# A change to a kernel

A Trainium2 kernel in raw Bass. Each change is traced through the code before it is run; then its result is given, and at the end why.

## The inputs

From the reference program:

~~~python
D_MODEL = 1024
BATCH = 1
SEQ = 512
DEPTH = 1
CHUNK = 64
CONV_W = D_MODEL
CONV_A_K = 3
LRU_W = D_MODEL
LRU_HEADS = 8
LRU_BW = LRU_W // LRU_HEADS
CONV_B_K = 4
LRU_C = 8.0
D_FF = 4 * D_MODEL
N_MOD = 6
N_IN = 3 * CONV_W + 2 * LRU_W + 2 * D_MODEL
EPS = 1e-6
SPLITS = (CONV_W, 2 * CONV_W, 3 * CONV_W, 3 * CONV_W + LRU_W,
          3 * CONV_W + 2 * LRU_W, 3 * CONV_W + 2 * LRU_W + D_MODEL)
kernel_name = "hybrid_shortconv_rglru_sandwich_adaln"
_drawn_inputs = setup_inputs
def setup_inputs(seed: int = 0) -> dict:
    key = jax.random.key(seed)
    ks = jax.random.split(key, 24)
    L, D = DEPTH, D_MODEL
    f32 = jnp.float32
    def nrm(k, shape, scale):
        return jax.random.normal(k, shape, f32) * scale
    u = jax.random.uniform(ks[15], (L, LRU_W), f32, 0.9, 0.999)
    return {
        "x": nrm(ks[0], (BATCH, SEQ, D), 1.0),
        "c": nrm(ks[1], (BATCH, D), 1.0),
        "w_mod": nrm(ks[2], (L, D, N_MOD * D), 0.5 * D ** -0.5),
        "b_mod": nrm(ks[3], (L, N_MOD * D), 0.02),
        "g_pre_mix": 1.0 + nrm(ks[4], (L, D), 0.02),
        "g_post_mix": 1.0 + nrm(ks[5], (L, D), 0.02),
        "w_in": nrm(ks[6], (L, D, N_IN), D ** -0.5),
        "conv_a_w": nrm(ks[7], (L, CONV_A_K, CONV_W), CONV_A_K ** -0.5),
        "conv_a_b": nrm(ks[8], (L, CONV_W), 0.02),
        "w_a_out": nrm(ks[9], (L, CONV_W, D), CONV_W ** -0.5),
        "conv_b_w": nrm(ks[10], (L, CONV_B_K, LRU_W), CONV_B_K ** -0.5),
        "conv_b_b": nrm(ks[11], (L, LRU_W), 0.02),
        "w_gate_r": nrm(ks[12], (L, LRU_HEADS, LRU_BW, LRU_BW), LRU_BW ** -0.5),
        "b_gate_r": nrm(ks[13], (L, LRU_W), 0.02),
        "w_gate_i": nrm(ks[14], (L, LRU_HEADS, LRU_BW, LRU_BW), LRU_BW ** -0.5),
        "b_gate_i": nrm(ks[16], (L, LRU_W), 0.02),
        "lru_lambda": jnp.log(u) - jnp.log1p(-u),
        "w_b_out": nrm(ks[17], (L, LRU_W, D), LRU_W ** -0.5),
        "w_o": nrm(ks[18], (L, D, D), D ** -0.5),
        "g_pre_mlp": 1.0 + nrm(ks[19], (L, D), 0.02),
        "g_post_mlp": 1.0 + nrm(ks[20], (L, D), 0.02),
        "w_mlp_up": nrm(ks[21], (L, D, D_FF), D ** -0.5),
        "w_mlp_down": nrm(ks[22], (L, D_FF, D), D_FF ** -0.5),
    }
def setup_inputs(seed=0):
    import zlib
    import numpy as np
    out = dict(_drawn_inputs(seed))
    spreads = {}
    factors = {'g_pre_mix': 5.911,
     'g_post_mix': 8.0,
     'conv_a_b': 64.0,
     'conv_b_b': 64.0,
     'b_gate_r': 200.0,
     'b_gate_i': 200.0,
     'g_pre_mlp': 28.139,
     'g_post_mlp': 104.964}
    for name, (base, spread) in spreads.items():
        noise = np.random.default_rng([zlib.crc32(name.encode()), seed]).standard_normal(out[name].shape)
        drawn = base * np.exp(spread * noise) if base else spread * noise
        out[name] = __import__('jax').numpy.asarray(drawn.astype(out[name].dtype))
    for name, factor in factors.items():
        out[name] = (out[name] * factor).astype(out[name].dtype)
    return out
~~~

## The kernel

This version passes the check below. Parts that the changes do not touch are left out, as marked.

~~~python
import concourse.bass as bass
from concourse import mybir
from contextlib import ExitStack
def hybrid_layer_kernel(nc, x, c, w_mod, b_mod, g_pre_mix, g_post_mix, w_in, conv_a_w, conv_a_b,
                        w_a_out, conv_b_w, conv_b_b, w_gate_r, b_gate_r, w_gate_i, b_gate_i,
                        lru_lambda, w_b_out, w_o, g_pre_mlp, g_post_mlp, w_mlp_up, w_mlp_down, out):
    f32 = mybir.dt.float32
    f32r = mybir.dt.float32r
    ALU = mybir.AluOpType
    ACT = mybir.ActivationFunctionType
    AX = mybir.AxisListType
    ds = bass.ds
    P = 128
    SEQ, D = x.shape[1], x.shape[2]
    NB = D // P
    TB = SEQ // P
    FB = w_mlp_up.shape[2] // P
    HALF = D // 2
    KA, KB = conv_a_w.shape[1], conv_b_w.shape[1]
    EPS = 1e-6
    LRU_C = 8.0
    RING = 4
    GROUPS = ((0, 1), (2, 3), (4, 5), (6, 7))
    PE_ROWS = 4
    N_FIRST, W0_RING = 6, 4
    U_GATE, U_BOUT, U_WO, U_UP = 4 * NB, 8 * NB, 9 * NB, 10 * NB
    NCONV = RING
    NPAIR = (FB - NCONV) // 2
    U_DOWN = U_UP + NCONV
    QUAD, TOK = NB // 2 * P, SEQ // 2
    PRODUCTS, SPLITS = 7, 4
    KHALF = FB // 2
    GROUP = 4
    DGROUPS = KHALF // GROUP
    CHUNKS = 2 * DGROUPS
# ... lines 36 to 42 left out
    w_sums = nc.dram_tensor("w_dn_sums", (4, CHUNKS, P, 2, HALF), f32, kind="Internal").ap()
    mod_row = nc.dram_tensor("mod_row", (1, 4 * D), f32, kind="Internal").ap()
    x_v = x[0].rearrange("(t p) d -> p t d", p=P)
    out_v = out[0].rearrange("(t p) d -> p t d", p=P)
    COL_B, COL_C, COL_V, COL_XB, COL_G, COL_UA, COL_UB = [j * D for j in range(7)]
    ctx = ExitStack()
    with ctx:
        def sem(name):
            return ctx.enter_context(nc.semaphore(name))
        def sb(name, shape, dt=f32):
            return ctx.enter_context(nc.sbuf_tensor(name, shape, dt))
# ... lines 54 to 63 left out
        stat = sb("stat", [P, 16])
# ... lines 65 to 67 left out
        KIB = 1024
        ROW = SEQ * 4
# ... lines 70 to 73 left out
        arena = ctx.enter_context(nc.sbuf_tensor("arena", [P, arena_bytes // 4], f32))
        O_XS, O_HT, O_YA, O_YB, O_RING, O_RAW, O_HM, O_MB, O_MR, O_GS = [
            base + KIB * k for k in (0, 16, 48, 80, 112, 144, 160, 176, 192, 200)]
        def at(name, shape, off, dt=f32):
            return nc.alloc_sbuf_tensor_at(name, shape, dt, offset=off)
        xs = at("xs", [P, TB, D], O_XS)
# ... lines 80 to 139 left out
        def sums21(n):
            return sums0[:, 0:2, :] if isinstance(n, int) and n == 0 else sums[:, 0:2, :]
        def sums34(n):
            return sums0[:, 2:4, :] if isinstance(n, int) and n == 0 else sums[:, 8:10, :]
        def sums13(n):
            return sums0[:, 1:3, :] if isinstance(n, int) and n == 0 else sums[:, 1:15:7, :]
# ... lines 146 to 158 left out
        ps = ctx.enter_context(nc.psum_tensor("ps", [P, 8, HALF], f32))
        B_R, B_I, B_T0, B_T1 = 4, 5, 6, 7
        C_GX, C_BS, C_BC, NEARLY = 0, NB, 2 * NB, 3 * NB
        C_GM, C_AB, C_BB, C_BR, C_BI, C_LAM, C_AW = [NEARLY + i * NB for i in range(7)]
        C_BW = C_AW + KA * NB
        NCOL = C_BW + KB * NB
# ... lines 165 to 211 left out
        out_done = sem("out_done")
# ... lines 213 to 283 left out
        y_sq = sem("y_sq")
        y_sqrt = sem("y_sqrt")
        y_gained = sem("y_gained")
# ... lines 287 to 307 left out
        prod_done = sem("prod_done")
# ... lines 309 to 320 left out
        hd_lo_ready = sem("hd_lo_ready")
        z_out = sem("z_out")
        raw_in = [raw_in0, raw_in1, raw_in2, raw_in3]
        xr_in = [xr_in0, xr_in1, xr_in2, xr_in3]
# ... lines 325 to 329 left out
        SP_STEPS = 16
        WO_ORDER = [0, 1, 2, RING, 3, RING + 1, RING + 2, RING + 3]
        WO_FRONT, WO_BACK = {RING: 0, RING + 1: 2, RING + 2: 3, RING + 3: RING + 2}, {RING: 1, RING + 1: RING, RING + 2: RING + 1}
        def wo_count(k):
            return split_count(U_WO) + WO_ORDER.index(k)
        def acc_count(g, m):
            return NB * g + m + 1 - PE_ROWS
        def col0_count(g):
            return sum(1 + len(ks) for ks in GROUPS[:g + 1])
        FIRST_BANK = ((0, 1, 2, 7), (3, 4, 5, 6))
        FIRST_DONE = ((1, 2, 3, 7), (4, 5, 6, 8))
        X_BANKS = 6
        X_LATE = {6: 4, 7: 5}
        FIRST_UNITS = ((0, 4, 0), (1, 0, 0), (2, 2, 0), (0, 5, 1), (1, 1, 1), (2, 3, 1))
        def bank(n, j):
            return FIRST_BANK[n][j] if isinstance(n, int) else j
        def done(n, j):
            return FIRST_DONE[n][j] if isinstance(n, int) else 4 * n + j + 1
        def gate_banks(n):
            return (1, 2) if isinstance(n, int) and n == 0 else (B_R, B_I)
        def split_count(u):
            return u - N_FIRST + 1
        def raw_count(u):
            return 16 * ((u - RING) // RING)
        def wait(eng, semaphore, count):
            if not isinstance(count, int) or count > 0:
                eng.wait_ge(semaphore, count)
        def mm3(dst, l_hi, l_lo, r_hi, r_lo, first, last, chained=False):
            nc.tensor.matmul(dst, l_hi, r_hi, start=first, stop=False, skip_group_check=chained)
            nc.tensor.matmul(dst, l_hi, r_lo, start=False, stop=False, skip_group_check=chained)
            return nc.tensor.matmul(dst, l_lo, r_hi, start=False, stop=last, skip_group_check=chained)
        OP_A11, OP_A12, OP_S2, OP_S1, OP_S3, OP_S4, OP_A22 = range(PRODUCTS)
        AFTER_P1, AFTER_P2, AFTER_P6, AFTER_P5, AFTER_P7, AFTER_P3, AFTER_P4 = range(1, PRODUCTS + 1)
        R1 = (4, 7)
        R2 = (5, 0)
        R3 = (6, 1)
        TX2, TX1, TX3, TX4 = range(4)
        D_A11, D_A12, D_S1, D_S2, D_S3, D_S4, D_A22 = range(PRODUCTS)
        DR1, DR3, DR2 = 2, 4, 6
        D_BANK = (DR1, DR3, DR2, DR1, DR1, DR2, DR1)
        D_END = DGROUPS * D_A22
        Z_ORDER = (2, 3, 0, 1)
        SUMS = (D_S1, D_S2, D_S3, D_S4)
        RAW_SLOTS = RING + CHUNKS
        RAW_Y = (2, 6, 0, 4, 1, 5, 3, 7)
        down_raw = [raw[:, j, :] for j in range(RING)] + [raw_y[:, j, :] for j in RAW_Y]
        down_raw_in = raw_in + rows_in[0:CHUNKS]
        def rows_before(b):
            return 16 * len(range(b, NB * len(GROUPS), M0_BUFS))
        def chunk_count(i):
            turn, slot = divmod(i, RAW_SLOTS)
            return 16 * turn + (raw_count(U_DOWN) if slot < RING else rows_before(slot - RING) + 16)
        def w_dn_part(upper, right, c):
            k = KHALF * upper + 2 * c
            return w_dn_v[:, k:k + 2, right * HALF:(right + 1) * HALF]
        DOWN_PART = {D_A11: (0, 0), D_A12: (1, 0), D_A22: (1, 1)}
        def chunk_rows(i):
            p, c = divmod(i, CHUNKS)
            return w_sums[SUMS.index(p), c] if p in SUMS else w_dn_part(*DOWN_PART[p], c)
        TREE = (P // 2, P // 4, P // 8, P // 16, P // 32, P // 64, P // 128)
        MOD_PARTS = ((0, 3 * D, 6), (3 * D, 4 * D, NB))
        def mod_count(i):
            return 16 * (1 + (i + 1) * (len(TREE) + 2))
        def sums_count(n):
            return 32 * n
        def sum_pieces():
            first = {D_S1: (0, 1), D_S3: (0, 0)}
            added = {D_S1: (1, 1), D_S2: (0, 0), D_S4: (1, 0), D_S3: (0, 1)}
            before = {D_S2: D_S1, D_S4: D_S2}
            for p in SUMS:
                for c in range(CHUNKS):
                    start = w_dn_part(*first[p], c) if p in first else w_sums[SUMS.index(before[p]), c]
                    yield w_sums[SUMS.index(p), c], start, w_dn_part(*added[p], c)
        def hid_part(upper, late, g):
            k = KHALF * upper + GROUP * g
            return hid[:, k:k + GROUP, late * TOK:(late + 1) * TOK]
        HD_PART = {D_A11: (0, 0), D_A12: (1, 0), D_S1: (0, 0), D_S2: (0, 0), D_S3: (0, 1), D_A22: (0, 0), D_S4: (1, 1)}
        HSUM_ORDER = (D_S1, D_S3, D_S2, D_A22)
        def wait_down(eng, p, tb):
            if tb == 0:
                eng.wait_ge(prod_done, PRODUCTS * NPAIR + p + 1)
            else:
                eng.wait_ge(unit_done, U_DOWN + CHUNKS * (p + 1))
        def hsum_count(p, g):
            return 4 + DGROUPS * HSUM_ORDER.index(p) + g + 1
        def copied_count(p, tb):
            return 2 * (D_A11, D_S1, D_S2).index(p) + tb + 1
        def summed_count(p, tb):
            return 2 * (D_S3, D_A12, D_S4).index(p) + tb + 1
        SUMMED_WITH = {D_S3: D_S1, D_A12: D_A11, D_S4: D_S2}
        def over_pairs(eng, step):
            step(0, 0, True)
            step(1, 1, True)
            with eng.Fori(1, NPAIR // 2 - 1) as q:
                step(2 * q, 0, True)
                step(2 * q + 1, 1, True)
            step(NPAIR - 2, 0, True)
            step(NPAIR - 1, 1, False)
        def load_vectors(eng, some, rows, base, semaphore):
            for off, vec in some:
                eng.dma_start(rows[off - base:off - base + vec.shape[0], :], vec).then_inc(semaphore, 16)
        block = ctx.enter_context(nc.Block())
        @block.sync
        def _(sp_eng):
            def load_unit(u, slot, src):
                wait(sp_eng, w_lo_ready, split_count(u - RING))
                sp_eng.sem_inc(loads_begun, 1)
                dst = raw[:, slot, :]
                if len(src.shape) == 3:
                    dst = dst.rearrange("p (k n) -> p k n", k=NB)
                sp_eng.dma_start(dst, src).then_inc(raw_in[slot], 16)
            def load_gates(n):
                wait(sp_eng, g_lo_ready, n)
                sp_eng.dma_start(graw[:, 0, :], w_gate_r[0, ds(n, 1)].rearrange("a p j -> p (a j)")).then_inc(graw_in, 16)
                sp_eng.dma_start(graw[:, 1, :], w_gate_i[0, ds(n, 1)].rearrange("a p j -> p (a j)")).then_inc(graw_in, 16)
            def load_mod0(g, m):
                r = NB * g + m
                if r >= M0_BUFS:
                    g0, m0 = divmod(r - M0_BUFS, NB)
                    if g0 == 0 and m0 < PE_ROWS:
                        sp_eng.wait_ge(mod0_rows, m0 + 1)
                    else:
                        sp_eng.wait_ge(mod0_acc, acc_count(g0, m0))
                k0 = GROUPS[g][0]
                src = w_mod_v[:, m, 0:2 * D].rearrange("p (a n) -> p a n", a=2)
                sp_eng.dma_start(mod0_raw[r % M0_BUFS][:, :, :], src[:, :, k0 * P:(k0 + 2) * P]).then_inc(rows_in[r % M0_BUFS], 16)
            def load_first_units(k):
                src = w_in_v[:, k, COL_C:COL_C + 3 * D].rearrange("p (j n) -> p j n", j=3)
                sp_eng.dma_start(raw0[:, k, :].rearrange("p (j n) -> p j n", j=3),
                                 src[:, :, 0:2 * P]).then_inc(raw0_in[k], 16)
            for t in range(TB):
                sp_eng.dma_start(xs[:, t, :], x_v[:, t, :]).then_inc(xr_in[t], 16)
            for m in range(NB):
                load_mod0(0, m)
# ... lines 464 to 474 left out
            def load_mix(n):
                for j, col in enumerate((COL_XB, COL_C, COL_V, COL_B)):
                    load_unit(4 * n + j, j, w_in_v[:, :, ds(col + n * P, P)])
                    if j == 0 and not isinstance(n, int):
                        load_gates(n - 1)
            load_mix(2)
            sp_eng.wait_ge(mod0_acc, acc_count(len(GROUPS) - 1, NB - 1))
            load_gates(0)
            load_gates(1)
# ... lines 484 to 487 left out
            b_cols = tuple((w_b_v, j * P) for j in range(RING))
            for j, (view, col) in enumerate(gate_cols):
                load_unit(U_GATE + j, j, view[:, :, ds(col, P)])
            def mod_and_next(n, nxt, nxt_cols):
                for j, (view, col) in enumerate(nxt_cols):
                    wait(sp_eng, mod_acc, 8 * n + 2 * j - 2)
                    sp_eng.sem_inc(loads_begun, 1)
                    sp_eng.dma_start(modraw[:, j % 2, :, :],
                                     w_mod_v[:, 2 * j:2 * j + 2, ds(2 * D + n * HALF, HALF)]).then_inc(modraw_in[j % 2], 16)
                    load_unit(U_GATE + 4 * n + 4 + j, j, view[:, :, ds(col + nxt * P, P)])
            mod_and_next(0, 1, gate_cols)
# ... lines 499 to 511 left out
            for t in range(TB):
                sp_eng.dma_start(xs[:, t, :], x_v[:, t, :]).then_inc(xr_in[t], 16)
            for j in range(NCONV):
                load_unit(U_UP + j, j, w_up_v[:, :, j * P:(j + 1) * P])
            def load_pair(n, b):
                if isinstance(n, int) and n < 2:
                    sp_eng.wait_ge(w_lo_ready, split_count(U_UP + 2 * b + 1))
                else:
                    sp_eng.wait_ge(wop_lo_ready, SPLITS * (n - 1))
                sp_eng.sem_inc(loads_begun, 1)
                lower, upper = slice(0, NB // 2), slice(NB // 2, NB)
                f1, f2 = NCONV * P + 2 * n * P, NCONV * P + 2 * n * P + P
                for i, (ks, col) in enumerate(((lower, f2), (upper, f2), (lower, f1), (upper, f1))):
                    sp_eng.dma_start(up_raw[:, b, i, :].rearrange("p (k n) -> p k n", k=NB // 2),
                                     w_up_v[:, ks, ds(col, P)]).then_inc(up_raw_in[b], 16)
            load_pair(0, 0)
            load_pair(1, 1)
            with sp_eng.Fori(1, NPAIR // 2) as q:
                load_pair(2 * q, 0)
                load_pair(2 * q + 1, 1)
            def load_chunk(i):
                if i >= RAW_SLOTS:
                    sp_eng.wait_ge(w_lo_ready, split_count(U_DOWN + i - RAW_SLOTS))
                slot = i % RAW_SLOTS
                sp_eng.dma_start(down_raw[slot].rearrange("p (k n) -> p k n", k=2), chunk_rows(i)).then_inc(down_raw_in[slot], 16)
            for j in range(RING):
                sp_eng.wait_ge(wop_lo_ready, SPLITS * (NPAIR - 1 + j // 2))
                sp_eng.sem_inc(loads_begun, 1)
                load_chunk(j)
            load_chunk(RING)
            load_chunk(RING + 1)
            for j, product in enumerate((AFTER_P1, AFTER_P2, AFTER_P3)):
                sp_eng.wait_ge(prod_done, PRODUCTS * (NPAIR - 1) + product)
                load_chunk(RING + 2 + 2 * j)
                load_chunk(RING + 3 + 2 * j)
            for i in range(RAW_SLOTS, CHUNKS * PRODUCTS):
                p, c = divmod(i, CHUNKS)
                if p in SUMS and c == 0:
                    sp_eng.wait_ge(sums_in, sums_count(CHUNKS * (SUMS.index(p) + 1)))
                load_chunk(i)
            for i, t in enumerate(Z_ORDER):
                for h in range(2):
                    sp_eng.wait_ge(z_out, 2 * i + h + 1)
                    sp_eng.dma_start(out_v[:, t, h * HALF:(h + 1) * HALF],
                                     xs[:, t, h * HALF:(h + 1) * HALF]).then_inc(out_done, 16)
            sp_eng.wait_ge(out_done, 16 * 2 * TB)
        @block.gpsimd
        def _(pool):
            nc.gpsimd.memset(ident[:, :], 0.0).then_inc(const_ready, 1)
            pool.wait_ge(const_ready, 1)
            nc.gpsimd.affine_select(out=ident[:, :], in_=ident[:, :], compare_op=ALU.not_equal, fill=1.0,
                                    base=0, pattern=[[-1, P]], channel_multiplier=1).then_inc(const_ready, 1)
            nc.gpsimd.memset(ones[:, :], 1.0).then_inc(const_ready, 1)
            nc.gpsimd.memset(eps_t[:, :], EPS).then_inc(const_ready, 1)
            def first_units_lo(k):
                pool.wait_ge(w0_hi_ready, k + 1)
                nc.gpsimd.tensor_tensor(w0_lo[:, k % W0_RING, :], raw0[:, k, :],
                                        w0_hi[:, k % W0_RING, :].bitcast(f32), ALU.subtract).then_inc(w0_lo_ready, 1)
            def input_lo(k):
                pool.wait_ge(h_hi, k + 1)
                nc.gpsimd.tensor_tensor(ht_lo[:, k, :], xnt[:, k, :], ht_hi[:, k, :].bitcast(f32), ALU.subtract).then_inc(h_lo, 1)
            first_units_lo(0)
            pool.wait_ge(h_lo, 1)
            input_lo(1)
            first_units_lo(1)
            for g in range(1, len(GROUPS)):
                k0, k1 = GROUPS[g]
                first_units_lo(k0)
                input_lo(k0)
                input_lo(k1)
                first_units_lo(k1)
            pool.wait_ge(mod0_sum, len(GROUPS))
            nc.gpsimd.memset(xbp[:, 0:KB - 1], 0.0).then_inc(const_ready, 1)
            nc.gpsimd.memset(cvp[:, 0:KA - 1], 0.0).then_inc(const_ready, 1)
            pieces = list(sum_pieces())
            def sum_piece(n):
                dst, start, more = pieces[n]
                wait(pool, sums_in, sums_count(n))
                pool.dma_start(dst, start).then_inc(sums_in, 16)
                pool.wait_ge(sums_in, sums_count(n) + 16)
                pool.dma_start(dst, more, accum_op=ALU.add).then_inc(sums_in, 16)
            for i in range(4):
                pool.wait_ge(unit_done, 4 * NB // 2 + 4 * i)
                nc.gpsimd.memset(modb[:, i * D:(i + 1) * D], 0.0).then_inc(zeromb_ready, 1)
            pool.wait_ge(zeromb_ready, 4)
            pool.dma_start(modb[0:1, :], b_mod[0:1, 2 * D:6 * D]).then_inc(pool_in0, 16)
            def mod_rows(i):
                first, end, blocks = MOD_PARTS[i]
                cs = slice(first, end)
                pool.wait_ge(mod_acc, 8 * blocks)
                done = 16 * (1 + i * (len(TREE) + 2))
                for half in TREE:
                    pool.dma_start(modb[0:half, cs], modb[half:2 * half, cs], accum_op=ALU.add,
                                   max_dma_last_dim=4 * D).then_inc(pool_in0, 16)
                    done += 16
                    pool.wait_ge(pool_in0, done)
                pool.dma_start(mod_row[0:1, cs], modb[0:1, cs]).then_inc(pool_in0, 16)
                pool.wait_ge(pool_in0, done + 16)
                pool.dma_start(modb[:, cs], mod_row[0:1, cs].to_broadcast([P, end - first])).then_inc(pool_in0, 16)
                pool.wait_ge(pool_in0, mod_count(i))
            MOD_AT = 11
            for n in range(0, len(pieces)):
                if n == MOD_AT:
                    mod_rows(0)
                    mod_rows(1)
                sum_piece(n)
        @block.scalar
        def _(act):
            A = nc.scalar.activation
            def split_hi(u, slot, u_free=None):
                if u_free is None:
                    u_free = 0 if isinstance(u, int) and u < N_FIRST + RING else u - RING + 1
                wait(act, unit_done, u_free)
                act.wait_ge(raw_in[slot], raw_count(u))
                A(w_hi[:, slot, :], raw[:, slot, :], ACT.Copy).then_inc(w_hi_ready, 1)
# ... lines 627 to 633 left out
            for t in range(TB):
                act.wait_ge(xr_in[t], 16)
                wait(act, x_sq, t)
                A(junk0[:, :], xs[:, t, :], ACT.Square, accum_out=stat[:, t:t + 1]).then_inc(x_sq, 1)
                act.wait_ge(x_sq, t + 1)
                A(stat[:, 4 + t:5 + t], stat[:, t:t + 1], ACT.Sqrt, scale=1.0 / D, bias=eps_t[:, 0:1]).then_inc(x_sqrt, 1)
            def first_units_hi(k):
                if k >= W0_RING:
                    act.wait_ge(kblock_done, k - W0_RING + 1)
                act.wait_ge(raw0_in[k], 16)
                A(w0_hi[:, k % W0_RING, :], raw0[:, k, :], ACT.Copy).then_inc(w0_hi_ready, 1)
            def modulate(k, g):
                act.wait_ge(col0_ready, col0_count(g))
                A(xnt[:, k, :], ps[:, k, :] if g == 0 else xnt[:, k, :], ACT.Identity, scale=s_mix[:, k:k + 1],
                  bias=mcol[:, k:k + 1]).then_inc(h_f32, 1)
                act.wait_ge(h_f32, k + 1)
                A(ht_hi[:, k, :], xnt[:, k, :], ACT.Copy).then_inc(h_hi, 1)
# ... lines 651 to 674 left out
            def split_gates(n):
                wait(act, gates_done, n)
                act.wait_ge(graw_in, 32 * (n + 1))
                A(g_hi[:, :, :], graw[:, :, :], ACT.Copy).then_inc(g_hi_ready, 1)
            def recurrence(n):
                act.wait_ge(gates_done, n + 1)
                bank_r, bank_i = gate_banks(n)
                A(r_t[:, :], ps[:, bank_r, :], ACT.Sigmoid, bias=cols[:, ds(C_BR + n, 1)]).then_inc(r_ready, 1)
                A(i_t[:, :], ps[:, bank_i, :], ACT.Sigmoid, bias=cols[:, ds(C_BI + n, 1)]).then_inc(i_ready, 1)
                act.wait_ge(r_ready, n + 1)
                A(t_t[:, :], r_t[:, :], ACT.Tanh, scale=k_pos[:, ds(n, 1)]).then_inc(t_ready, 1)
                A(a_t[:, :], r_t[:, :], ACT.Exp, scale=k_neg[:, ds(n, 1)]).then_inc(a_ready, 1)
                act.wait_ge(a_ready, n + 1)
                A(q_t[:, :], a_t[:, :], ACT.Square).then_inc(q_ready, 1)
            def recurrence_root(n):
                act.wait_ge(q2_ready, n + 1)
                A(q_t[:, :], q_t[:, :], ACT.Sqrt).then_inc(mult_ready, 1)
# ... lines 692 to 757 left out
            def w_o_hi(k):
                j = k % RING
                if k >= RING:
                    act.wait_ge(unit_done, U_BOUT + k + 1)
                act.wait_ge(raw_in[j], raw_count(U_WO + k))
                A((wo2_hi if k < RING else w_hi)[:, j, :], raw[:, j, :], ACT.Copy).then_inc(w_hi_ready, 1)
# ... lines 764 to 773 left out
            def y_squares(t):
# ... lines 775 to 778 left out
                for h in range(2):
                    A(junk[:, h * HALF:(h + 1) * HALF], ps[:, 2 * (t % 2) + h, :], ACT.Square,
                      accum_out=ysum[:, 2 * t + h:2 * t + h + 1]).then_inc(y_sq, 1)
                    if h == 0:
                        act.wait_ge(y_sq, 3 * t + 1)
                        A(ysum[:, 2 * TB + t:2 * TB + t + 1], ysum[:, 2 * t:2 * t + 1], ACT.Identity, scale=1.0 / D,
                          bias=eps_t[:, 0:1]).then_inc(y_sq, 1)
                act.wait_ge(y_sq, 3 * t + 3)
                A(stat[:, 12:13], ysum[:, 2 * t + 1:2 * t + 2], ACT.Sqrt, scale=1.0 / D,
                  bias=ysum[:, 2 * TB + t:2 * TB + t + 1]).then_inc(y_sqrt, 1)
            def up_split_hi(j):
                split_hi(U_UP + j, j, U_WO + j + 1)
            for t in range(TB):
# ... lines 792 to 796 left out
                act.wait_ge(x1_ready, t + 1)
                A(junk[:, :], xs[:, t, :], ACT.Square, accum_out=stat[:, t:t + 1]).then_inc(x1_sq, 1)
                act.wait_ge(x1_sq, t + 1)
                A(stat[:, 13:14], stat[:, t:t + 1], ACT.Sqrt, scale=1.0 / D, bias=eps_t[:, 0:1]).then_inc(x1_sqrt, 1)
                if t == TB - 2:
                    up_split_hi(1)
# ... lines 803 to 808 left out
                for k in range(NB // 2):
                    A(h2f[t // 2][:, k, t % 2 * P:(t % 2 + 1) * P], ps[:, B_R + 2 * (t % 2), k * P:(k + 1) * P], ACT.Identity,
                      scale=s_mlp[:, k:k + 1], bias=mcol[:, NB + k:NB + k + 1]).then_inc(h2_f32, 1)
                for part, semaphore in enumerate((h2_f32, h2_f32_dve)):
                    act.wait_ge(semaphore, NB // 2 * (t + 1))
                    ks = slice(part * NB // 2, (part + 1) * NB // 2)
                    cs = slice(t % 2 * P, (t % 2 + 1) * P)
                    A(h2_hi[:, t // 2, ks, cs], h2f[t // 2][:, ks, cs], ACT.Copy).then_inc(h2_hi_ready, 1)
            def conv_hidden(j):
                act.wait_ge(unit_done, U_UP + j + 1)
                wait(act, hid_ready, j - 1)
                A(relu_t[:, j % 2, :], ps[:, j, :], ACT.Relu).then_inc(relu_ready, 1)
                act.wait_ge(relu_ready, j + 1)
                A(hid[:, j, :], relu_t[:, j % 2, :], ACT.Square).then_inc(hid_ready, 1)
            def tx_split_hi(i, count):
                act.wait_ge(tx_f32, count)
                A(tx_hi[i][:, :, :].rearrange("p k n -> p (k n)"), tx[:, i, :], ACT.Copy).then_inc(tx_hi_ready, 1)
            def op_hi_a1(n, b):
                act.wait_ge(up_raw_in[b], 64 * (n // 2 + 1) if isinstance(n, int) else 32 * (n - b + 2))
                A(wop_hi[:, OP_A11:OP_A12 + 1, :], up_raw[:, b, 2:4, :], ACT.Copy).then_inc(wop_hi_ready, 1)
            def op_hi_s21(n):
                act.wait_ge(sums_ready, 3 * n + 2)
                A(wop_hi[:, OP_S2:OP_S1 + 1, :], sums21(n), ACT.Copy).then_inc(wop_hi_ready, 1)
            def op_hi_s34(n):
                act.wait_ge(sums_ready, 3 * n + 3)
                A(wop_hi[:, OP_S3:OP_S4 + 1, :], sums34(n), ACT.Copy).then_inc(wop_hi_ready, 1)
            def op_hi_a22(n, b):
                A(wop_hi[:, OP_A22, :], up_raw[:, b, 1, :], ACT.Copy).then_inc(wop_hi_ready, 1)
            def hidden_f1(n):
                act.wait_ge(c12_ready, n + 1)
                A(cf[:, 0, :], cf[:, 0, :], ACT.Relu).then_inc(cf1_relu, 1)
                act.wait_ge(cf1_relu, n + 1)
                A(hid[:, ds(NCONV + 2 * n, 1), :], cf[:, 0:1, :], ACT.Square).then_inc(hid_ready, 1)
# ... lines 842 to 855 left out
            def down_hi(i):
                if i < RING:
                    act.wait_ge(prod_done, PRODUCTS * (NPAIR - 1) + (AFTER_P2, AFTER_P5, AFTER_P3, AFTER_P4)[i])
                else:
                    act.wait_ge(unit_done, U_DOWN + i - RING + 1)
                act.wait_ge(down_raw_in[i % RAW_SLOTS], chunk_count(i))
                A(w_hi[:, i % RING, :], down_raw[i % RAW_SLOTS], ACT.Copy).then_inc(w_hi_ready, 1)
            def down_copy(dst, p, tb):
                wait_down(act, p, tb)
                A(dst[:, tb, :], ps[:, D_BANK[p] + tb, :], ACT.Copy).then_inc(d_copied, 1)
            def hidden_f2_relu(n, b):
                act.wait_ge(prod_done, PRODUCTS * n + AFTER_P4)
                wait(act, hid_ready, NCONV + 2 * n)
                A(cf[:, 1, 0:TOK], ps[:, R1[b], 0:TOK], ACT.Relu, scale=-1.0).then_inc(cf2_relu, 1)
                act.wait_ge(c22_ready, n + 1)
                A(cf[:, 1, TOK:SEQ], c22_sb[:, :], ACT.Relu, scale=-1.0).then_inc(cf2_relu, 1)
            def hidden_f2(n):
                act.wait_ge(cf2_relu, 2 * n + 2)
                A(hid[:, ds(NCONV + 2 * n + 1, 1), :], cf[:, 1:2, :], ACT.Square).then_inc(hid_ready, 1)
# ... lines 875 to 928 left out
            def z_square(t, h, src):
                A(junk2[:, h * HALF:(h + 1) * HALF], src, ACT.Square,
                  accum_out=zsum[:, 2 * t + h:2 * t + h + 1]).then_inc(y_sq, 1)
            def z_first(t, h, src, count):
                z_square(t, h, src)
                act.wait_ge(y_sq, 3 * TB + count)
                A(zsum[:, 2 * TB + t:2 * TB + t + 1], zsum[:, 2 * t + h:2 * t + h + 1], ACT.Identity, scale=1.0 / D,
                  bias=eps_t[:, 0:1]).then_inc(y_sq, 1)
            def z_second(t, h, src, count):
                z_square(t, h, src)
                act.wait_ge(y_sq, 3 * TB + count)
                A(stat[:, 12 + t:13 + t], zsum[:, 2 * t + h:2 * t + h + 1], ACT.Sqrt, scale=1.0 / D,
                  bias=zsum[:, 2 * TB + t:2 * TB + t + 1]).then_inc(y_sqrt, 1)
            for a in range(2, DGROUPS * PRODUCTS):
# ... lines 943 to 949 left out
                if a == DGROUPS * D_A12 + 2:
                    for tb in range(2):
                        down_copy(d_p1, D_A11, tb)
                    act.wait_ge(gm_ready, 2)
                    A(modb[:, 3 * D + HALF:4 * D], modb[:, 3 * D + HALF:4 * D], ACT.Identity, scale=-1.0).then_inc(gm_ready, 1)
                if a == DGROUPS * D_S2 + 2:
                    for tb in range(2):
# ... lines 957 to 969 left out
            for t in range(2):
                wait_down(act, D_A22, t)
                z_second(t, 1, ps[:, DR1 + t, :], 10 + t + 1)
        @block.vector
        def _(dve):
            V = nc.vector
            def f(t):
                return t.bitcast(f32)
            def split_lo(u, slot):
                dve.wait_ge(w_hi_ready, split_count(u))
                V.tensor_tensor(w_lo[:, slot, :], raw[:, slot, :], f(w_hi[:, slot, :]), ALU.subtract).then_inc(w_lo_ready, 1)
# ... lines 981 to 1022 left out
            def modulation_columns(g):
                dve.wait_ge(mod0_sum, g + 1)
                k0, k1 = GROUPS[g][0], GROUPS[g][-1] + 1
                V.tensor_tensor(mcol[:, k0:k1], ps[:, B_T1, k0:k1], cols[:, C_BS + k0:C_BS + k1], ALU.add).then_inc(col0_ready, 1)
                for k in GROUPS[g]:
                    V.scalar_tensor_tensor(s_mix[:, k:k + 1], ps[:, B_T1, NB + k:NB + k + 1], cols[:, C_BC + k:C_BC + k + 1],
                                           cols[:, C_GX + k:C_GX + k + 1], ALU.add, ALU.mult).then_inc(col0_ready, 1)
# ... lines 1030 to 1033 left out
            for t in range(TB):
                dve.wait_ge(x_sqrt, t + 1)
                V.reciprocal(stat[:, 8 + t:9 + t], stat[:, 4 + t:5 + t]).then_inc(x_rstd, 1)
                dve.wait_ge(x_rstd, t + 1)
                V.tensor_scalar(xs[:, t, :], xs[:, t, :], stat[:, 8 + t:9 + t], None, ALU.mult).then_inc(x_norm, 1)
            accumulate(0, range(PE_ROWS, NB))
            dve.wait_ge(x_tr, X_BANKS)
# ... lines 1041 to 1062 left out
            def diagonal_product(src, count):
                wait(dve, diag_step, 2 * count)
                V.tensor_tensor(picked, src.rearrange("p (b j) -> p b j", j=P),
                                ident[:, None, :].to_broadcast([P, HALF // P, P]), ALU.mult).then_inc(diag_step, 1)
            def diagonal_sum(dst, count):
                dve.wait_ge(diag_step, 2 * count + 1)
                V.tensor_reduce(dst, picked, AX.X, ALU.add).then_inc(diag_step, 1)
            def recurrence_gates(n):
                dve.wait_ge(i_ready, n + 1)
                V.tensor_tensor(i_t[:, :], i_t[:, :], xc[:, :], ALU.mult).then_inc(ix_ready, 1)
                dve.wait_ge(q_ready, n + 1)
                V.scalar_tensor_tensor(q_t[:, :], q_t[:, :], 1.0, t_t[:, :], ALU.add, ALU.mult).then_inc(q2_ready, 1)
            def recurrence_scan(n):
                dve.wait_ge(mult_ready, n + 1)
                dve.wait_ge(ix_ready, n + 1)
                V.tensor_tensor(i_t[:, :], i_t[:, :], q_t[:, :], ALU.mult).then_inc(bx_ready, 1)
                dve.wait_ge(bx_ready, n + 1)
                V.tensor_tensor_scan(hm[:, ds(n, 1), :].rearrange("p a n -> p (a n)"), a_t[:, :], i_t[:, :], 0.0, ALU.mult, ALU.add).then_inc(scan_ready, 1)
# ... lines 1081 to 1132 left out
                def mod_chunk(j):
                    dve.wait_ge(modraw_in[j % 2], 16 * (2 * n + j // 2 + 1))
                    for a in range(2):
                        wait(dve, mod_acc, 8 * n + 2 * j + a)
                        V.scalar_tensor_tensor(modb[:, ds(n * HALF, HALF)], modraw[:, j % 2, a, :],
                                               c_act[:, 2 * j + a:2 * j + a + 1], modb[:, ds(n * HALF, HALF)],
                                               ALU.mult, ALU.add).then_inc(mod_acc, 1)
# ... lines 1140 to 1158 left out
            def w_o_lo(k):
                j = k % RING
                dve.wait_ge(w_hi_ready, wo_count(k))
                hi, lo = (wo2_hi, wo2_lo) if k < RING else (w_hi, w_lo)
                V.tensor_tensor(lo[:, j, :], raw[:, j, :], f(hi[:, j, :]), ALU.subtract).then_inc(w_lo_ready, 1)
            DIAGONALS = range(2, 2 + RING)
# ... lines 1165 to 1190 left out
            def sum_13(n, b):
                dve.wait_ge(up_raw_in[b], 64 * (n // 2 + 1) if isinstance(n, int) else 32 * (n - b + 2))
                V.tensor_tensor(sums13(n), up_raw[:, b, 1:3, :],
                                up_raw[:, b, 0:1, :].to_broadcast([P, 2, QUAD]), ALU.add).then_inc(sums_ready, 1)
            def sum_2(n, b):
                dve.wait_ge(sums_ready, 3 * n + 1)
                V.tensor_tensor(sums21(n)[:, 0, :], sums21(n)[:, 1, :], up_raw[:, b, 2, :], ALU.add).then_inc(sums_ready, 1)
            def sum_4(n, b):
                dve.wait_ge(sums_ready, 3 * n + 2)
                V.tensor_tensor(sums34(n)[:, 1, :], sums21(n)[:, 0, :], up_raw[:, b, 3, :], ALU.add).then_inc(sums_ready, 1)
# ... lines 1201 to 1203 left out
            for t in range(TB):
# ... lines 1205 to 1207 left out
                for h in range(2):
                    dve.wait_ge(y_sq, 3 * t + 2 * h + 1)
                    V.tensor_tensor(y1[:, h * HALF:(h + 1) * HALF], ps[:, 2 * (t % 2) + h, :],
                                    modb[:, h * HALF:(h + 1) * HALF], ALU.mult).then_inc(y_gained, 1)
                dve.wait_ge(y_sqrt, t + 1)
                V.reciprocal(stat[:, 14:15], stat[:, 12:13]).then_inc(y_rstd, 1)
                dve.wait_ge(y_rstd, t + 1)
                dve.wait_ge(y_gained, 2 * t + 2)
                dve.wait_ge(xr_in[t], 32)
                V.scalar_tensor_tensor(xs[:, t, :], y1[:, :], stat[:, 14:15], xs[:, t, :], ALU.mult, ALU.add).then_inc(x1_ready, 1)
                if t == TB - 2:
                    split_lo(U_UP, 0)
                if t == TB - 1:
                    split_lo(U_UP + 3, 3)
                dve.wait_ge(x1_sqrt, t + 1)
                V.reciprocal(stat[:, 15:16], stat[:, 13:14]).then_inc(x1_rstd, 1)
                dve.wait_ge(x1_rstd, t + 1)
                wait(dve, xn2_tr, t)
                V.tensor_scalar(xn2[:, :], xs[:, t, :], stat[:, 15:16], None, ALU.mult).then_inc(xn2_ready, 1)
                if t == TB - 2:
                    split_lo(U_UP + 1, 1)
# ... lines 1229 to 1246 left out
            def tx_split_lo(i, count):
                dve.wait_ge(tx_hi_ready, count)
                V.tensor_tensor(tx_lo[i][:, :, :].rearrange("p k n -> p (k n)"), tx[:, i, :],
                                f(tx_hi[i][:, :, :]).rearrange("p k n -> p (k n)"), ALU.subtract).then_inc(tx_lo_ready, 1)
            def op_lo_a1(n, b):
                dve.wait_ge(wop_hi_ready, SPLITS * n + 1)
                V.tensor_tensor(wop_lo[:, OP_A11:OP_A12 + 1, :], up_raw[:, b, 2:4, :], f(wop_hi[:, OP_A11:OP_A12 + 1, :]),
                                ALU.subtract).then_inc(wop_lo_ready, 1)
            def op_lo_s21(n):
                dve.wait_ge(wop_hi_ready, SPLITS * n + 2)
                V.tensor_tensor(wop_lo[:, OP_S2:OP_S1 + 1, :], sums21(n), f(wop_hi[:, OP_S2:OP_S1 + 1, :]),
                                ALU.subtract).then_inc(wop_lo_ready, 1)
            def op_lo_s34(n):
                dve.wait_ge(wop_hi_ready, SPLITS * n + 3)
                V.tensor_tensor(wop_lo[:, OP_S3:OP_S4 + 1, :], sums34(n), f(wop_hi[:, OP_S3:OP_S4 + 1, :]),
                                ALU.subtract).then_inc(wop_lo_ready, 1)
            def op_lo_a22(n, b):
                dve.wait_ge(wop_hi_ready, SPLITS * n + 4)
                V.tensor_tensor(wop_lo[:, OP_A22, :], up_raw[:, b, 1, :], f(wop_hi[:, OP_A22, :]),
                                ALU.subtract).then_inc(wop_lo_ready, 1)
# ... lines 1267 to 1295 left out
            def split_lo_down(i):
                dve.wait_ge(w_hi_ready, split_count(U_DOWN + i))
                V.tensor_tensor(w_lo[:, i % RING, :], down_raw[i % RAW_SLOTS], f(w_hi[:, i % RING, :]), ALU.subtract).then_inc(w_lo_ready, 1)
            def hidden_lo(a):
                p, g = divmod(a, DGROUPS)
                dve.wait_ge(hd_hi_ready, a + 1)
                V.tensor_tensor(hd_lo[:, a % 2, :, :], hid_part(*HD_PART[p], g), f(hd_hi[:, a % 2, :, :]),
                                ALU.subtract).then_inc(hd_lo_ready, 1)
# ... lines 1304 to 1318 left out
            dve.wait_ge(tx_f32, 1)
            V.tensor_tensor(tx[:, TX3, :], b22, b12, ALU.subtract).then_inc(tx_f32, 1)
            V.scalar_tensor_tensor(tx[:, TX2, :], tx[:, TX1, :], -1.0, b22, ALU.mult, ALU.subtract).then_inc(tx_f32, 1)
            dve.wait_ge(tx_f32, 3)
            V.scalar_tensor_tensor(tx[:, TX4, :], tx[:, TX2, :], -1.0, b21, ALU.mult, ALU.subtract).then_inc(tx_f32, 1)
            tx_split_lo(TX1, 1)
            tx_split_lo(TX2, 2)
            op_lo_a1(0, 0)
            op_lo_s21(0)
            tx_split_lo(TX3, 3)
            tx_split_lo(TX4, 4)
            over_pairs(dve, pair)
            split_lo_down(1)
            hidden_lo(1)
            hidden_sum(D_A11, 0)
            split_lo_down(2)
            split_lo_down(3)
            hidden_sum(D_A11, 1)
            def down_add(dst, p, tb):
                wait_down(dve, p, tb)
                dve.wait_ge(d_copied, copied_count(SUMMED_WITH[p], tb))
                V.tensor_tensor(dst[:, tb, :], dst[:, tb, :], ps[:, D_BANK[p] + tb, :], ALU.add).then_inc(d_summed, 1)
            def z_half(t, h):
                if t < 2:
                    return d_p1[:, t, :] if h == 0 else y2[:, t, HALF:D]
                return (d_u2 if h == 0 else d_p5)[:, t - 2, :]
            def z_gain(t, h, src, squared):
                dve.wait_ge(y_sq, 3 * TB + squared)
                V.tensor_tensor(z_half(t, h), src, modb[:, 3 * D + h * HALF:3 * D + (h + 1) * HALF],
                                ALU.mult).then_inc(y_gained, 1)
            def z_rows(t, gained):
                dve.wait_ge(y_sqrt, TB + Z_ORDER.index(t) + 1)
                V.reciprocal(stat[:, t:t + 1], stat[:, 12 + t:13 + t]).then_inc(y_rstd, 1)
                dve.wait_ge(y_rstd, TB + Z_ORDER.index(t) + 1)
                dve.wait_ge(y_gained, 2 * TB + gained)
                for h in range(2):
                    cs = slice(h * HALF, (h + 1) * HALF)
                    V.scalar_tensor_tensor(xs[:, t, cs], z_half(t, h), stat[:, t:t + 1], xs[:, t, cs],
                                           ALU.mult, ALU.add).then_inc(z_out, 1)
            for a in range(2, DGROUPS * PRODUCTS):
                p, g = divmod(a, DGROUPS)
                hidden_lo(a)
                split_lo_down(2 * a)
                split_lo_down(2 * a + 1)
                if p <= D_S2:
                    hidden_sum(p, g)
                if a == DGROUPS * D_S4 + 1:
                    for tb in range(2):
                        down_add(d_p5, D_S3, tb)
                if a == DGROUPS * D_S4 + 2:
                    for tb in range(2):
                        down_add(d_p1, D_A12, tb)
                if a == D_END:
                    dve.wait_ge(gm_ready, 3)
                    for t in range(2, TB):
                        z_gain(t, 1, d_p5[:, t - 2, :], 2 * (t - 2) + 1)
                if a == D_END + 1:
                    for tb in range(2):
                        down_add(d_u2, D_S4, tb)
                    z_gain(0, 0, d_p1[:, 0, :], 5)
                if a == D_END + 2:
                    for t in range(2, TB):
                        z_gain(t, 0, d_u2[:, t - 2, :], 8 + t - 1)
                    z_gain(1, 0, d_p1[:, 1, :], 7)
            for t in range(2, TB):
                z_rows(t, 3 + t - 1)
            for t in range(2):
                z_gain(t, 1, ps[:, DR1 + t, :], 10 + t + 1)
                z_rows(t, 7 + t)
        @block.tensor
        def _(pe):
            def column_unit(u, slot, r_hi, r_lo, bank):
                pe.wait_ge(w_lo_ready, split_count(u))
                for k in range(NB):
                    last = mm3(ps[:, bank, :], w_hi[:, slot, k * P:(k + 1) * P], w_lo[:, slot, k * P:(k + 1) * P],
                               r_hi[:, k, :], r_lo[:, k, :], k == 0, k == NB - 1)
                last.then_inc(unit_done, 1)
            pe.wait_ge(c_in, 16)
            pe.wait_ge(const_ready, 2)
            nc.tensor.transpose(ps[:, B_T0, 0:NB], crows[:, :], ident[0:NB, 0:NB]).then_inc(c_sum, 1)
            def unread(count, dst):
                for _ in range(count):
                    nc.tensor.transpose(dst, ident[:, :], ident[:, :])
            def mod0_direct(blocks):
                for m in blocks:
                    pe.wait_ge(rows_in[m], 16)
                    for a in range(2):
                        for k in GROUPS[0]:
                            last = nc.tensor.matmul(ps[:, B_T1, a * NB + k:a * NB + k + 1],
                                                    mod0_raw[m][:, a, k * P:(k + 1) * P], c_act[:, m:m + 1],
                                                    start=m + a + k == 0, stop=False, skip_group_check=True)
                    last.then_inc(mod0_rows, 1)
            def mod0_columns(g):
                pe.wait_ge(mod0_acc, acc_count(g, NB - 1))
                if g == 1:
                    pe.wait_ge(vec_in, 16 * len(vectors))
                    nc.tensor.transpose(ps[:, B_T1, P:P + NCOL - NEARLY], vrows[0:NCOL - NEARLY, :],
                                        ident[0:NCOL - NEARLY, 0:NCOL - NEARLY])
                for k in GROUPS[g]:
                    for a in range(2):
                        last = nc.tensor.matmul(ps[:, B_T1, a * NB + k:a * NB + k + 1], mod0[:, a, k * P:(k + 1) * P],
                                                ones[:, 0:1], start=g > 0, stop=True, skip_group_check=True)
                last.then_inc(mod0_sum, 1)
            last_tokens = ps[:, X_BANKS - 1, (TB - 1) * P:]
            unread(9, last_tokens)
            pe.wait_ge(early_in, 16 * len(early))
            pe.wait_ge(cact, 1)
            nc.tensor.transpose(ps[:, B_T0, P:P + NEARLY], erows[:, :], ident[0:NEARLY, 0:NEARLY]).then_inc(cols_sum, 1)
            unread(10, last_tokens)
            for t in range(TB):
                pe.wait_ge(x_norm, t + 1)
                for k in range(X_BANKS):
                    last = nc.tensor.transpose(ps[:, k, t * P:(t + 1) * P], xs[:, t, k * P:(k + 1) * P], ident[:, :])
                    if t == TB - 1:
                        last.then_inc(x_tr, 1)
# ... lines 1434 to 1440 left out
            for k, late in X_LATE.items():
                pe.wait_ge(xnt_ready, late - 3)
                for t in range(TB):
                    last = nc.tensor.transpose(ps[:, late, t * P:(t + 1) * P], xs[:, t, k * P:(k + 1) * P], ident[:, :])
                    if t == TB - 1:
                        last.then_inc(x_tr, 1)
            pe.wait_ge(xnt_ready, 3)
            unread(12, ps[:, 2, 0:P])
            COLUMNS_AT = {(1, 1): 1, (3, 1): 2, (5, 1): 3}
            for k in range(NB):
# ... lines 1451 to 1466 left out
                if k < W0_RING:
                    last.then_inc(kblock_done, 1)
            pe.wait_ge(col0_ready, col0_count(len(GROUPS) - 1))
            column_unit(N_FIRST, 2, ht_hi, ht_lo, bank(0, 3))
            def gates(n):
# ... lines 1472 to 1483 left out
            def mix(n):
                pe.wait_ge(xc_tap, n)
                column_unit(4 * n, 0, ht_hi, ht_lo, 0)
                gates(n - 1)
                pe.wait_ge(c_copied, n)
                column_unit(4 * n + 1, 1, ht_hi, ht_lo, 1)
                pe.wait_ge(cv_ready, n)
                column_unit(4 * n + 2, 2, ht_hi, ht_lo, 2)
                pe.wait_ge(ya_f32, n)
                column_unit(4 * n + 3, 3, ht_hi, ht_lo, 3)
# ... lines 1494 to 1506 left out
            def gate(n, bank_sems, before, after_g):
                u = U_GATE + 4 * n
                pe.wait_ge(bank_sems[0], n + before)
                column_unit(u, 0, ht_hi, ht_lo, 0)
                after_g()
                pe.wait_ge(bank_sems[1], n + before)
                column_unit(u + 1, 1, ht_hi, ht_lo, 1)
                pe.wait_ge(bank_sems[2], n + before)
                pe.wait_ge(ya_lo_ready, NB)
                column_unit(u + 2, 2, ya_hi, ya_lo, 2)
                pe.wait_ge(bank_sems[3], n + before)
                column_unit(u + 3, 3, ht_hi, ht_lo, 3)
# ... lines 1519 to 1529 left out
            TR_AFTER = 5
            def transposes(t):
                pe.wait_ge(xn2_ready, t + 1)
                if t >= 2:
                    pe.wait_ge(h2_f32, NB // 2 * (t - 1))
                    pe.wait_ge(h2_f32_dve, NB // 2 * (t - 1))
                for k in range(NB):
                    last = nc.tensor.transpose(ps[:, B_R + k // 4 + 2 * (t % 2), (k % 4) * P:(k % 4 + 1) * P],
                                               xn2[:, k * P:(k + 1) * P], ident[:, :])
                last.then_inc(xn2_tr, 1)
# ... lines 1540 to 1581 left out
            def product(op, x_hi, x_lo, bank, opens, closes):
                for k in range(NB // 2):
                    cs = slice(k * P, (k + 1) * P)
                    last = mm3(ps[:, bank, 0:TOK], wop_hi[:, op, cs], wop_lo[:, op, cs], x_hi[:, k, :], x_lo[:, k, :],
                               opens and k == 0, closes and k == NB // 2 - 1, True)
                last.then_inc(prod_done, 1)
# ... lines 1588 to 1619 left out
            def down(a, tb, ks):
                p, g = divmod(a, DGROUPS)
                for k in ks:
                    i = 2 * a + k // 2
                    if k % 2 == 0:
                        pe.wait_ge(w_lo_ready, split_count(U_DOWN + i))
                    cs = slice(k % 2 * HALF, (k % 2 + 1) * HALF)
                    mm = mm3(ps[:, D_BANK[p] + tb, :], hd_hi[:, a % 2, k, tb * P:(tb + 1) * P],
                             hd_lo[:, a % 2, k, tb * P:(tb + 1) * P], w_hi[:, i % RING, cs], w_lo[:, i % RING, cs],
                             p in (D_A11, D_A12, D_S1) and g + k == 0, g == DGROUPS - 1 and k == GROUP - 1, True)
                return mm
            DOWN_AFTER = {D_S2: (d_copied, copied_count(D_A11, 0)), D_S3: (d_copied, copied_count(D_S2, 0)),
# ... lines 1632 to 1653 left out
_INS = ['x', 'c', 'w_mod', 'b_mod', 'g_pre_mix', 'g_post_mix', 'w_in', 'conv_a_w', 'conv_a_b',
        'w_a_out', 'conv_b_w', 'conv_b_b', 'w_gate_r', 'b_gate_r', 'w_gate_i', 'b_gate_i',
        'lru_lambda', 'w_b_out', 'w_o', 'g_pre_mlp', 'g_post_mlp', 'w_mlp_up', 'w_mlp_down']
_OUTS = [((1, 512, 1024), 'float32')]
def kernel(**inputs):
# ... lines 1659 to 1664 left out
    for name in _INS:
        a = _np.ascontiguousarray(inputs[name])
        arrays[f"in_{name}_dram"] = a
        args.append(nc.dram_tensor(f"in_{name}_dram", a.shape, _mybir.dt.from_np(a.dtype), kind="ExternalInput").ap())
    for i, (shape, dtype) in enumerate(_OUTS):
        dt = _mybir.dt.from_np(_np.dtype(dtype))
        args.append(nc.dram_tensor(f"out_{i}_dram", shape, dt, kind="ExternalOutput").ap())
# ... lines 1672 to 1675 left out
~~~

## The check

Each version is built for the chip and then run in the instruction-level simulator with its race detector on. The run must end, and the outputs must be finite and agree with the reference within bounds. A version can fail by a data race, a semaphore race, a deadlock, NaN or inf, wrong values, a read of memory that it has not written, or a refusal by the build. The simulator fills memory that was never written with NaN and refuses most reads of bytes that still belong to an earlier tile.

## Change 1, to the kernel above

~~~diff
--- before.py
+++ after.py
@@ -369,6 +369,9 @@
         D_BANK = (DR1, DR3, DR2, DR1, DR1, DR2, DR1)
         D_END = DGROUPS * D_A22
         Z_ORDER = (2, 3, 0, 1)
+        HALVES = ((0, 0, HALF), (1, 0, HALF))
+        Z_PIECES = {2: HALVES, 3: HALVES, 0: HALVES, 1: ((0, 0, HALF), (1, 0, HALF // 2), (1, HALF // 2, HALF))}
+        Z_STORES = sum(len(pieces) for pieces in Z_PIECES.values())
         SUMS = (D_S1, D_S2, D_S3, D_S4)
         RAW_SLOTS = RING + CHUNKS
         RAW_Y = (2, 6, 0, 4, 1, 5, 3, 7)
@@ -549,12 +552,14 @@
                 if p in SUMS and c == 0:
                     sp_eng.wait_ge(sums_in, sums_count(CHUNKS * (SUMS.index(p) + 1)))
                 load_chunk(i)
-            for i, t in enumerate(Z_ORDER):
-                for h in range(2):
-                    sp_eng.wait_ge(z_out, 2 * i + h + 1)
-                    sp_eng.dma_start(out_v[:, t, h * HALF:(h + 1) * HALF],
-                                     xs[:, t, h * HALF:(h + 1) * HALF]).then_inc(out_done, 16)
-            sp_eng.wait_ge(out_done, 16 * 2 * TB)
+            stored = 0
+            for t in Z_ORDER:
+                for h, first, end in Z_PIECES[t]:
+                    stored += 1
+                    cs = slice(h * HALF + first, h * HALF + end)
+                    sp_eng.wait_ge(z_out, stored)
+                    sp_eng.dma_start(out_v[:, t, cs], xs[:, t, cs]).then_inc(out_done, 16)
+            sp_eng.wait_ge(out_done, 16 * Z_STORES)
         @block.gpsimd
         def _(pool):
             nc.gpsimd.memset(ident[:, :], 0.0).then_inc(const_ready, 1)
@@ -1343,7 +1348,10 @@
                     return d_p1[:, t, :] if h == 0 else y2[:, t, HALF:D]
                 return (d_u2 if h == 0 else d_p5)[:, t - 2, :]
             def z_gain(t, h, src, squared):
-                dve.wait_ge(y_sq, 3 * TB + squared)
+                if squared is None:
+                    wait_down(dve, D_A22, t)
+                else:
+                    dve.wait_ge(y_sq, 3 * TB + squared)
                 V.tensor_tensor(z_half(t, h), src, modb[:, 3 * D + h * HALF:3 * D + (h + 1) * HALF],
                                 ALU.mult).then_inc(y_gained, 1)
             def z_rows(t, gained):
@@ -1351,9 +1359,9 @@
                 V.reciprocal(stat[:, t:t + 1], stat[:, 12 + t:13 + t]).then_inc(y_rstd, 1)
                 dve.wait_ge(y_rstd, TB + Z_ORDER.index(t) + 1)
                 dve.wait_ge(y_gained, 2 * TB + gained)
-                for h in range(2):
-                    cs = slice(h * HALF, (h + 1) * HALF)
-                    V.scalar_tensor_tensor(xs[:, t, cs], z_half(t, h), stat[:, t:t + 1], xs[:, t, cs],
+                for h, first, end in Z_PIECES[t]:
+                    cs = slice(h * HALF + first, h * HALF + end)
+                    V.scalar_tensor_tensor(xs[:, t, cs], z_half(t, h)[:, first:end], stat[:, t:t + 1], xs[:, t, cs],
                                            ALU.mult, ALU.add).then_inc(z_out, 1)
             for a in range(2, DGROUPS * PRODUCTS):
                 p, g = divmod(a, DGROUPS)
@@ -1383,7 +1391,7 @@
             for t in range(2, TB):
                 z_rows(t, 3 + t - 1)
             for t in range(2):
-                z_gain(t, 1, ps[:, DR1 + t, :], 10 + t + 1)
+                z_gain(t, 1, ps[:, DR1 + t, :], None)
                 z_rows(t, 7 + t)
         @block.tensor
         def _(pe):
~~~

### Trace

1. The hunks in order.
   - Constants: `HALVES`, `Z_PIECES` and `Z_STORES` are added. Token blocks 2, 3 and 0 keep two pieces; block 1 gets three, its right half being cut at `HALF // 2`.
   - `sync`: the final stores loop over pieces, wait on `z_out`, read `xs`, write `out_v` and count on `out_done`.
   - `z_gain`: with `squared` None it calls `wait_down(dve, D_A22, t)` in place of the `y_sq` wait.
   - `z_rows`: `scalar_tensor_tensor` runs per piece, incrementing `z_out`.
   - Tail of `vector`: `z_gain(t, 1, ps[:, DR1 + t, :], None)` for t = 0, 1, on PSUM banks 2 and 3.

2. Piece geometry. D = 1024, so HALF = 512. `HALVES` gives columns 0:512 and 512:1024. For block 1, `slice(h * HALF + first, h * HALF + end)` gives 0:512, 512:768 and 768:1024. Together they cover the row once, with no gap or overlap. `Z_STORES` = 2 + 2 + 2 + 3 = 9.

3. Does each store wait for its own piece? DVE calls `z_rows` in the order 2, 3, 0, 1, which is `Z_ORDER`. `z_out` therefore reaches 1, 2 for block 2, 3, 4 for block 3, 5, 6 for block 0 and 7, 8, 9 for block 1. On `sync`, `stored` is raised before `wait_ge(z_out, stored)`. The first store waits for 1 with columns 0:512 of block 2; a middle one waits for 5 with 0:512 of block 0; the last waits for 9 with 768:1024 of block 1. All `z_out` increments shown come from DVE, and each sits on the instruction that writes the piece. The counts match.

4. Does a store race with a later DVE write? The store at count 8 reads `xs[:, 1, 512:768]` while DVE may be writing `xs[:, 1, 768:1024]`. The bytes differ, and the HBM destinations differ likewise. Several stores share `out_done`, a case where the Trainium skill, on the DMA page, warns that intermediate counts prove nothing; but only the total, 16 * 9 = 144, is awaited, and that needs every store to finish.

5. Operands of the smaller pieces. `z_half(1, 0)` is `d_p1[:, 1, :]`, and `z_half(1, 1)` is `y2[:, 1, HALF:D]`, 512 columns. `[:, first:end]` yields 512, 256 and 256 columns, equal to the widths of `xs[:, t, cs]`. Both tensor inputs and the output span the same partitions, and the scalar is `stat[:, t:t + 1]`. Nothing in the shapes gives a build objection.

6. The gain count. `y_gained` in this phase rises by two at `D_END`, by one at `D_END + 1`, and by three at `D_END + 2`: six. The tail gain for t = 0 makes seven and `z_rows(0, 7)` waits for `2 * TB + 7`; t = 1 makes eight. The diff leaves these increments on one engine and in the same program order. No deadlock follows: `wait_down` depends on PE alone, and ACT already waits on the same counts.

7. What does `wait_down(dve, D_A22, t)` wait for? `D_A22` is 6. For t = 0 it is `prod_done >= PRODUCTS * NPAIR + 7`; for t = 1 it is `unit_done >= U_DOWN + CHUNKS * 7`. These mark the end of the accumulation in banks `DR1` = 2 and 3. PE's write therefore precedes DVE's read. The signalling lines of PE's tail are left out, but ACT's printed tail relies on the very same calls before it reads the same banks.

8. What did the removed wait also do? It was `dve.wait_ge(y_sq, 3 * TB + squared)` with `squared` = 11 and 12. By count, blocks 2, 3, 0 and 1 each give three `y_sq` increments (square, identity, square), twelve in all; the eleventh and twelfth come from `z_second(0, ...)` and `z_second(1, ...)`. So DVE formerly read bank 2 only after ACT's `Square` of bank 2 was complete, and bank 3 only after the `Square` of bank 3.

9. Is a data dependency lost there? `z_square` reads `src` and writes `junk2` and `zsum`. `z_gain(t, 1)` writes `y2[:, t, HALF:D]`, not the source, so it overwrites nothing ACT reads, unless `junk2` and `y2` share bytes; their allocations are left out. The root is still guarded: `z_rows` waits on `y_sqrt`, raised by the `Sqrt` that follows the square. Values therefore stay right as far as bytes are concerned.

10. What of the bank itself? ACT now runs
   `wait_down(act, D_A22, t)` then `z_second(t, 1, ps[:, DR1 + t, :], 10 + t + 1)`,
   and DVE runs
   `wait_down(dve, D_A22, t)` then `V.tensor_tensor(z_half(t, h), src, ...)` with `src` = `ps[:, DR1 + t, :]`.
   Both are released by one PE increment. Each reads the whole 2 KiB bank, 512 fp32 on 128 partitions. No semaphore places either after the other.

11. Can something earlier on DVE still hold it back? Before the t = 0 gain come `z_rows(2)` and `z_rows(3)`, which wait on `y_sqrt` values `TB + 1` and `TB + 2`, from blocks 2 and 3, not from block 0's square. So DVE can stand at `wait_down` when PE finishes, with ACT there too. For t = 1, `z_rows(0)` waits for `y_sqrt` at `TB + 3`, which orders DVE after ACT's square of bank 2 only; ACT's next instruction, the square of bank 3, may overlap DVE's work on block 0 and its read of bank 3. Both pairs are unordered.

12. Is reading against reading a fault? The Trainium skill's PSUM page says two engines on the same bank and quadrant at once raise `PSUM_COLLISION`, with ScalarE reads against VectorE reads included, and that colliding readers mostly get wrong data. The earlier code respects this: in the y phase, `dve.wait_ge(y_sq, 3 * t + 2 * h + 1)` puts the DVE read of `ps[:, 2 * (t % 2) + h, :]` after ACT's square of that bank, although the product goes to `y1`. Likewise `down_add` waits for `d_copied`. The removed wait was of that kind.

13. Does the other use of bank 2 or 3 matter? While DVE and ACT read bank 2, PE may still be working on bank 3, which is separate. The `z_gain` calls within the loop keep integer `squared` values, so their in-place products on `d_p5`, `d_u2` and `d_p1` remain ordered after the squares.

14. Weighing. Stores, counts, shapes and PE-to-DVE ordering hold. One fault stands: ACT's `Square` and DVE's gain read PSUM banks 2 and 3 with nothing between them, after both are freed by the same PE signal. The forecast is a PSUM bank conflict reported as a data race. The remaining chance of passing rests on a detector that ignores two reads.

Verdict before the run: it fails with a data race (chance of passing: 23 in 100).

### Result

The version failed with a data race.

~~~text
PsumBankConflict: PSUM bank conflict (core 0): Activation READ(ps) and the earlier DVE READ(ps) both use PSUM bank 2, partitions 0-31, and nothing orders them: the earlier instruction is DVE instruction #699 and engine Activation is only synchronized with DVE instructions through #692.
Prior Instruction I-3255 : DVE TensorTensor wait:S[prod_done]>=105 out=[dt.float32@y2_144_set+512:[[2048, 128], [1, 512]]] in=[dt.float32@ps_set+1024:[[4096, 128], [1, 512]], dt.float32@modb_69_set+3584:[[4096, 128], [1, 512]]] op=AluOpType.mult  update:S[y_gained]++1
Current Instruction I-2046 : ACT Activation wait:S[prod_done]>=105 out=[dt.float32@junk2_145_set+512:[[1024, 128], [1, 512]], dt.float32@zsum_set+1:[[12, 128], [1, 1]]] in=[dt.float32@ps_set+1024:[[4096, 128], [1, 512]], 0, 1, 0] func=ActivationFunctionType.Square  update:S[y_sq]++1
~~~

## Trying a fix

Steps 8, 10 and 12 found it: DVE #699, the t = 0 gain, and ACT's `Square` both wait only for `prod_done` >= 105, that is 7 * 14 + 7, and read bank 2. ACT knows DVE through #692. The t = 1 pair on bank 3 needs the same cure.

~~~diff
--- before.py
+++ after.py
@@ -1392,5 +1392,5 @@
                 z_rows(t, 3 + t - 1)
             for t in range(2):
-                z_gain(t, 1, ps[:, DR1 + t, :], None)
+                z_gain(t, 1, ps[:, DR1 + t, :], 10 + t + 1)
                 z_rows(t, 7 + t)
         @block.tensor
~~~

Counts 11 and 12 above `3 * TB` are reached when ACT's squares of banks 2 and 3 complete, and those squares follow PE, so both gains are ordered after both engines. ACT needs nothing from these gains, so no cycle arises. The three pieces of block 1 and the total of 144 on `out_done` stay; their counts were checked in the trace but the run stopped before them, a small risk. Chance of passing: 96 in 100.

The patched version passed the check.

The run confirms that the two `y_sq` waits and the three-piece store of block 1 pass together; it was not run on a chip, and no run tested the bank 3 wait alone. The patch cures the fault. It gives up the overlap of the tail gains with ACT's squares, so that part of the change is taken back, and no call now reaches the `squared is None` branch of `z_gain`.

## Why change 1 failed

The deciding rule is in the Trainium skill's PSUM page: two engines may not use one bank and quadrant at once, reads included. Before the change, `y_sq` at 12 + 11 = 23 and 12 + 12 = 24 protected these lines. That is a real order, since each increment sits on the `Square` itself. A chip would be harmed when the reads overlap (not run).

The trace in hindsight. The forecast was right. Steps 8, 10 and 11 decided it, and they hold.

A statement in step 12 is false: "Likewise `down_add` waits for `d_copied`", as if for a bank. The copies and sums paired by `SUMMED_WITH` use different banks: D_S1 in `DR2` and D_S3 in `DR1`, D_A11 in `DR1` and D_A12 in `DR3`, D_S2 in `DR1` and D_S4 in `DR2`. That wait orders ACT's write of the SBUF `dst` before the add.

Step 7 rested on left-out PE lines. The result settles step 14's doubt: the detector does count two reads. The bank 3 pair of step 11 is not in the message; the patched version orders it by 24.

To carry over. When a wait on another engine's reader is replaced by a wait on the PSUM producer, check whether that reader still has an order against the engine that dropped the wait. Two engines' accesses to one PSUM bank and quadrant need one, even when both only read.
